# A change to a kernel

A Trainium2 kernel in raw Bass. Each change is traced through the code before it is run; then its result is given, and at the end why.

## The inputs

From the reference program:

~~~python
D_MODEL = 1024
BATCH = 1
SEQ = 512
DEPTH = 1
CHUNK = 64
POOL_WIDTH = D_MODEL // 2
POOL_GROUPS = 4
POOL_GROUP_DIM = POOL_WIDTH // POOL_GROUPS
POOL_WINDOWS = (2, 4, 8, 16)
CONV_WIDTH = D_MODEL // 2
CONV_K = 31
D_FF = 4 * D_MODEL
IN_COLS = POOL_WIDTH + 2 * CONV_WIDTH + 2 * D_MODEL
EPS = 1e-6
NSA_HEADS = 8
NSA_KV_GROUPS = 2
NSA_HPG = NSA_HEADS // NSA_KV_GROUPS
NSA_HEAD_DIM = 64
N_NSA_BRANCH = 3
CMP_LEN = 32
CMP_STRIDE = 16
CMP_HIDDEN = 128
SLC_LEN = 64
SLC_TOPK = 16
WINDOW = 512
Q_BLOCK = 128
FORCE_SCORE = 1.0e4
GLA_HEADS = 4
GLA_DK = 64
GLA_DV = 128
GLA_GATE_RANK = 16
GLA_GATE_TAU = 16.0
GLA_CHUNK = 64
ROPE_THETA = 500000.0
ROPE_DIM = NSA_HEAD_DIM // 4
D_FF_2 = (8 * D_MODEL + 3 * 256 - 1) // (3 * 256) * 256
NEG_INF = -1e30
NSA_Q_COLS = NSA_HEADS * NSA_HEAD_DIM
NSA_KV_COLS = N_NSA_BRANCH * 2 * NSA_KV_GROUPS * NSA_HEAD_DIM
NSA_GATE_COLS = NSA_HEADS * N_NSA_BRANCH
GLA_QK_COLS = GLA_HEADS * GLA_DK
GLA_V_COLS = GLA_HEADS * GLA_DV
def setup_inputs(seed=0):
    out = dict(first_inputs(seed))
    for name, value in second_inputs(seed + 1).items():
        if name != "x":
            out[name + "_2"] = value
    return out
def setup_inputs(seed=0):
    import zlib
    import numpy as np
    out = dict(_drawn_inputs(seed))
    spreads = {}
    factors = {'conv_b': 2.851,
     'conv_ln_b': 5.95,
     'norm_mix_2': 6.48,
     'cmp_pe_k_2': 8.0,
     'cmp_pe_v_2': 38.038,
     'cmp_k_w1_2': 3.97,
     'cmp_k_w2_2': 4.038,
     'gla_gate_b_2': 5.708,
     'gla_norm_2': 8.0,
     'norm_ffn_2': 17.057}
    for name, (base, spread) in spreads.items():
        noise = np.random.default_rng([zlib.crc32(name.encode()), seed]).standard_normal(out[name].shape)
        drawn = base * np.exp(spread * noise) if base else spread * noise
        out[name] = jnp.asarray(drawn.astype(out[name].dtype))
    for name, factor in factors.items():
        out[name] = (out[name] * factor).astype(out[name].dtype)
    return out
~~~

## The kernel

This version passes the check below. Parts that the changes do not touch are left out, as marked.

~~~python
import itertools
import numpy as np
import concourse.bass as bass
from concourse import mybir
from contextlib import ExitStack
P = 128
T = 512
D = 1024
KT = D // P
TT = T // P
POOL_G = 4
CONV_K = 31
# ... lines 13 to 15 left out
SLAB = 256
# ... lines 17 to 21 left out
LEVELS = 7
# ... lines 23 to 40 left out
    def wait(self, eng, back=0):
# ... lines 42 to 77 left out
def build(nc, a, out):
    f32, f32r, bf16 = mybir.dt.float32, mybir.dt.float32r, mybir.dt.bfloat16
    ALU, ACT, AX = mybir.AluOpType, mybir.ActivationFunctionType, mybir.AxisListType
    ADD, SUB, MUL, MAX = ALU.add, ALU.subtract, ALU.mult, ALU.max
    def at(name, shape, dt, kb):
        return nc.alloc_sbuf_tensor_at(name, [P] + shape, dt, offset=16512 + int(kb * KB))
    def f(ap):
        return ap.bitcast(f32)
    XT = at("x_T", [KT, T], f32, 0)
    HHI, HLO = at("h_hi", [KT, T], f32r, 16), at("h_lo", [KT, T], f32r, 32)
    RING = 2
# ... lines 89 to 103 left out
    SB = 105
    SQ = [at(f"sq{i}", [T], f32, SB + 2 * i) for i in range(2)]
    HS = [at(f"h_now{i}", [T], f32, SB + 4 + 2 * i) for i in range(2)]
    SQA, RS, RSTD = (at(n, [T], f32, SB + 8 + 2 * j) for j, n in enumerate(("sq_sum", "root", "rstd")))
    ROOTR, RSTDR = at("root_rows", [P], f32, SB + 10), at("rstd_rows", [P], f32, SB + 10.5)
    R1 = 119.5
# ... lines 110 to 127 left out
    Y = at("y_T", [KT, T], f32, R1 + 66)
# ... lines 129 to 136 left out
    UHI, ULO = at("u_hi", [KT, T], f32r, R1), at("u_lo", [KT, T], f32r, R1 + 16)
    FF = [at(f"f_now{i}", [T], f32, SB + 2 * i) for i in range(2)]
    G = [nc.alloc_psum_tensor(f"gemm{i}", [P, T], f32) for i in range(4)]
    M = [nc.alloc_psum_tensor(f"misc{i}", [P, T], f32) for i in range(4)]
    ctx = ExitStack()
    sems = {}
    def S(name):
        if name not in sems:
            sems[name] = ctx.enter_context(nc.semaphore(name))
        return sems[name]
    raw_ready = [S(f"raw_ready{i}") for i in range(RING)]
    evac = [S(f"evacuated{i}") for i in range(4)]
# ... lines 149 to 155 stand in the diff
    PH, s_at, b_at = {}, 0, 0
    for name, n, bps in [("in", 14, 2), ("pool_out", 2, 4), ("conv_out", 2, 4), ("wo", 4, 2)] + \
            [("up0", 4, 2), ("up1", 4, 2), ("down0", 4, 2), ("up2", 4, 2), ("down1", 4, 2), ("up3", 4, 2),
             ("down2", 4, 2), ("down3", 4, 2)] + \
            [("small", 1, 1), ("gla", 6, 2), ("nsa", 5, 2), ("merge_b", 4, 2), ("merge_a", 4, 2), ("branch2", 4, 4), ("wout", 4, 2),
             *FFN_PHASES]:
        PH[name] = (s_at, n, b_at, bps)
        s_at, b_at = s_at + n, b_at + n * bps
    N_SLABS = s_at
    BLOCKS_BEFORE = []
    for s0, n, b0, bps in PH.values():
        BLOCKS_BEFORE += [b0 + j * bps for j in range(n)]
    BLOCKS_BEFORE.append(b_at)
    PIECES = [4 if PH["nsa"][0] + 3 <= s < PH["nsa"][0] + 5 else 3 if PH["branch2"][0] <= s < PH["branch2"][0] + 4 or s == PH["small"][0] else 2
# ... lines 170 to 176 left out
    def evac_at(m, i=0, per=0):
        return evac[m % 4], m // 4 + 2 + i * (per // 4)
    EARLY = {PH["up0"][0] + 1: 0, PH["up0"][0] + 2: 1, PH["small"][0]: 2}
    SLABS_AT = [3 if s == PH["up0"][0] else 2 if s == PH["small"][0] + 1 else 1 for s in range(N_SLABS)]
    EARLY_RAW, EARLY_HI, EARLY_LO = UPRAW + [SMRAW], UPHI + [SMW], UPLO + [SMW]
    RING_SLABS = [s for s in range(N_SLABS) if s not in EARLY]
    SLOT = {s: r % RING for r, s in enumerate(RING_SLABS)}
# ... lines 184 to 192 left out
    def col(name, j=0, h=False):
        return PV[:, ROW0[name] + j:ROW0[name] + j + 1]
# ... lines 195 to 240 left out
    MXC, SMC, FC = (at(n, [TT * HEADS], f32, R1 + 86 + 0.125 * j) for j, n in enumerate(("cmp_max", "cmp_sum", "cmp_factor")))
# ... lines 242 to 245 left out
    AHI, ALO = at("ffn_in_hi", [8, 4, T // 2], f32r, R1), at("ffn_in_lo", [8, 4, T // 2], f32r, R1 + 32)
    ASUM = at("ffn_in_sums", [4, 4, T // 2], f32, R1 + 48)
    FRAW = [at(f"ffn_raw{i}", [KT, SLAB], f32, kb) for i, kb in enumerate((R1 + 64, 48, 64))]
    FLO_ = [at(f"ffn_lo{i}", [KT, SLAB], f32r, kb) for i, kb in enumerate((R1 + 64, 48, 64))]
    FHI_ = [at(f"ffn_hi{i}", [KT, SLAB], f32r, kb) for i, kb in enumerate((56, 72))]
# ... lines 251 to 257 stand in the diff
    OTK = at("out_tokens", [TT, D], f32, R1)
    XG = at("x_gained", [KT, T], f32, R1 + 16)
    ROOT_TOK, RSTD_TOK = at("out_root", [TT], f32, SB + 12), at("out_rstd", [TT], f32, SB + 12.5)
    SQE = at("end_squares", [2, T], f32, R1 + 82)
    END, HALF = PH["fdown_end"][2], T // 2
# ... lines 263 to 276 left out
    A_OUT_STEP = [n + 2 if n % 8 == 6 else n + 1 for n in BLOCK_STEP]
    H2, F2 = 7 * KT, 4 * KT
    SIDE = [slice(0, HALF), slice(HALF, T)]
# ... lines 280 to 308 stand in the diff
            sp.dma_start(XTOK[:, t, :], a["x"][0, t * P:(t + 1) * P, :]).then_inc(S(f"x_loaded{t}"), 16)
        def load(s, pieces):
            assert len(pieces) == PIECES[s]
            if s in EARLY:
                if s == PH["small"][0]:
                    sp.wait_ge(S("fhi_ready"), 4 * KT)
                else:
                    sp.wait_ge(S("block_full"), PH["wo"][2])
# ... lines 317 to 319 left out
            if s in PREV:
                sp.wait_ge(S("lo_done"), PREV[s] + 1)
            for dst, src in pieces:
                sp.dma_start(dst, src).then_inc(raw_ready[SLOT[s]], 16)
        def halves(s, w, k0, c0, kts=KT):
# ... lines 325 to 357 left out
        s0 = PH["small"][0]
# ... lines 359 to 361 left out
        for j, c0 in enumerate((C2_QG, C2_KG, C2_VG, C2_VG + SLAB, C2_RG, C2_RG + SLAB,
                                C2_KV, C2_KV + SLAB, C2_KV + 2 * SLAB)):
# ... lines 364 to 369 left out
        s0 = PH["merge_b"][0]
# ... lines 371 to 384 left out
        s0 = PH["branch2"][0]
# ... lines 386 to 389 left out
        run("wout", tiles(a["w_out_2"][0]))
# ... lines 391 to 424 left out
    def _(pe):
        def gemm(s, m, kts, col0, hi, lo, ready=None):
            pe.wait_ge(evac[m % 4], m // 4 + 1)
            bank, first = G[m % 4], True
            for n, kt in enumerate(kts):
                if ready:
                    ready(n)
                for w, x in ((hi_of, hi), (hi_of, lo), (lo_of, hi)):
                    last = n == len(kts) - 1 and w is lo_of
                    mm = nc.tensor.matmul(bank[:], w(s)[:, kt, col0:col0 + P], x(n), start=first, stop=last)
                    first = False
            mm.then_inc(S("block_full"), 1)
        def slab(s, hi, lo, kts=range(KT), ready=None):
            pe.wait_ge(S("lo_done"), s + 1)
            for b in range(2):
                gemm(s, BLOCKS_BEFORE[s] + b, kts, P * b, hi, lo, ready if b == 0 else None)
        def h(t):
            return lambda n: t[:, n, :]
# ... lines 443 to 471 left out
        def mean_rows(src, start, stop, bank=M[0]):
            for j in range(TT):
                mm = nc.tensor.matmul(bank[32 * j:32 * j + 32, 0:P], INV[1024][:, 0:32], src[:, j * P:(j + 1) * P], start=start, stop=stop)
            return mm
        def spread_rstd(bank, n):
            pe.wait_ge(S("rows_inverted"), n)
            for j in range(TT):
                mm = nc.tensor.matmul(bank[:, j * P:(j + 1) * P], SEL[:, j:j + 1].broadcast_to([P, P]), RSTDR[:], start=True, stop=True)
            mm.then_inc(S("rstd_spread"), 1)
# ... lines 481 to 496 left out
        nc.tensor.matmul(M[0][:], INV[D][:], DIAG[:].rearrange("p t n -> p (t n)"), start=True, stop=True).then_inc(S("mean_ready"), 1)
# ... lines 498 to 524 left out
        def half_depth(name, j, hi, lo, first=0, count=4):
# ... lines 526 to 637 left out
        pe.wait_ge(S("lo_done"), PH["down3"][0] + 4)
# ... lines 639 to 644 left out
        half_mean(0, SQ[1][:], False, True).then_inc(S("left_mean"), 1)
# ... lines 646 to 656 left out
        s0, _, m0, _ = PH["small"]
# ... lines 658 to 660 left out
        def first_in():
            blocks = [(s0, 0, m0), (s0 + 1, 0, m0 + 1), (s0 + 1, P, m0 + 2)]
            pe.wait_ge(S("lo_done"), s0 + 2)
            for _, _, m in blocks:
                pe.wait_ge(evac[m % 4], m // 4 + 1)
            for half in range(2):
                for k in range(KT):
# ... lines 668 to 675 left out
                    if half == 0 and k == 3:
                        half_mean(1, SQA[:], True, False)
                        pe.wait_ge(S("right_squared"), 1)
                        half_mean(1, SQ[0][:], False, False)
                        pe.wait_ge(S("right_squared"), 2)
                        half_mean(1, SQ[1][:], False, True).then_inc(S("mean_ready"), 1)
                    if half == 0 and k == 5:
                        pe.wait_ge(S("rows_inverted"), 3)
# ... lines 684 to 700 stand in the diff
        for t in range(TT):
            mm = nc.tensor.matmul(b1[:, t * 32:t * 32 + 32], SMALL[64:128, t * P:(t + 1) * P], PAIR32[64:128, :], start=True, stop=True)
        mm.then_inc(S("gates_T"), 1)
# ... lines 704 to 710 stand in the diff
                mm = nc.tensor.transpose(bank[:, t * P:(t + 1) * P], src[:, t * P:(t + 1) * P], IDENT[:])
            mm.then_inc(S(sem), 1)
        def v_head(hd):
            pe.wait_ge(*evac_at(BLOCKS_BEFORE[s0 + 3] + hd))
# ... lines 715 to 722 left out
        def level(l):
# ... lines 724 to 729 left out
            for j in range(2):
                banks = take(2 * j), take(2 * j + 1)
                last = TT // 2 - 1 if l < LEVELS else TT - 1
# ... lines 733 to 740 left out
        def half(j, b, inside=None, at_kt=0):
            s = s0 + j
            m = BLOCKS_BEFORE[s] + b
            if b == 0:
                pe.wait_ge(S("lo_done"), s + 1)
            gemm(s, m, range(KT), P * b, h(HHI), h(HLO), lambda n: inside() if inside and n == at_kt else None)
        def v_branch(i):
            pe.wait_ge(*evac_at(BLOCKS_BEFORE[s0 + 7] + 3 + 2 * i))
# ... lines 749 to 916 left out
        for b in range(mM - 4, mM):
            if b % 4 >= 2:
                pe.wait_ge(*evac_at(b))
# ... lines 920 to 932 left out
        s0, _, b0, _ = PH["branch2"]
        for j in range(4):
            pe.wait_ge(S("lo_done"), s0 + j + 1)
            for b in range(4):
                if j == 0 and b in (1, 2):
                    pe.wait_ge(*evac_at(mM + 5 + b))
                hi, lo = ((OAHI, OALO), (OBHI, OBLO))[b % 2]
# ... lines 940 to 977 stand in the diff
                                          x[:, a_:a_ + 2, k // 2, :], start=k == 0 and n == 0, stop=k == KT - 1 and n == 2)
            mm.then_inc(S("block_full"), 1)
        def down_block(c, j, b):
            f_ = PH[f"fdown_{c}"][0] - SF + j
            m = PH[f"fdown_{c}"][2] + 4 * j + b
            if b == 0:
                pe.wait_ge(S("lo_done"), SPLIT_AT[f_] + 1)
            pe.wait_ge(evac[m % 4], m // 4 + 1)
# ... lines 986 to 992 left out
            mm.then_inc(S("block_full"), 1)
        def last_down(j, b, first, last):
            f_, m = PH["fdown2"][0] - SF + j, PH["fdown2"][2] + 2 * j + b
            if first == 0:
                pe.wait_ge(S("lo_done"), SPLIT_AT[f_] + 1)
                pe.wait_ge(evac[m % 4], m // 4 + 1)
            for n in range(first, last):
                k, (w, x) = n // 3, ((FHI_[f_ % 2], ACTH), (FHI_[f_ % 2], ACTL), (FLO_[f_ % 3], ACTH))[n % 3]
                if j == 0 and n % 3 == 0:
                    pe.wait_ge(S("hlo_ready"), fbase + 16 + k + 1)
# ... lines 1003 to 1023 stand in the diff
                product(w, p)
            for b in range(2):
                up_block(w, b)
            if w in LAST_W[0:4]:
                for j in range(2):
                    for b in range(4):
                        down_block(LAST_W.index(w), j, b)
# ... lines 1031 to 1038 left out
        def end_block(q):
            half, b = q // 2, q % 2
            pe.wait_ge(evac[(END + q) % 4], (END + q) // 4 + 1)
# ... lines 1042 to 1046 left out
            mm.then_inc(S("block_full"), 1)
# ... lines 1048 to 1058 left out
        pe.wait_ge(S("lo_done"), SPLIT_AT[E_SLAB] + 1)
        for q in range(3):
            end_block(q)
        pe.wait_ge(S("x_gained"), KT + 6)
        pe.wait_ge(S("end_gained"), 2)
        pe.wait_ge(*evac_at(END))
        pe.wait_ge(*evac_at(END + 1))
# ... lines 1066 to 1068 left out
        end_mean(0, SQA[:], True, True).then_inc(S("mean_ready"), 1)
# ... lines 1070 to 1089 left out
    def _(act):
        act.dma_start(SETUP[:], a["setup"].rearrange("p (n c) -> p n c", c=P)).then_inc(S("setup_loaded"), 16)
        root = Count(S("root_ready"))
        def split_hi(s):
            if s < N_SLABS:
                act.wait_ge(*raw_full(s))
                if s in PREV:
                    act.wait_ge(S("block_full"), BLOCKS_BEFORE[PREV[s] + 1])
                nc.scalar.activation(part(hi_of(s), s), part(raw_of(s), s), ACT.Copy).then_inc(S("hi_done"), SLABS_AT[s])
        def full(m, i=0, per=0):
            act.wait_ge(S("block_full"), m + 1 + i * per)
# ... lines 1101 to 1202 left out
        s0, _, b0, _ = PH["wo"]
# ... lines 1204 to 1218 left out
        def root_of_rows(n, root=None, bank=M[0]):
            act.wait_ge(S("mean_ready"), n)
            if root:
                act.wait_ge(S("rows_inverted"), root - 1)
            nc.scalar.activation(ROOTR[:], bank[:, 0:P], ACT.Sqrt, bias=EPSB[:]).then_inc(S("rows_rooted"), 1)
# ... lines 1224 to 1260 left out
        def first_copy(j, m, i):
            full(m, i, 4)
            nc.scalar.activation(Y[:, j + 4 * i, :], G[m % 4][:], ACT.Copy).then_inc(evac[m % 4], 1)
        def last_square(base):
            def evacuate(j, m, i):
                act.wait_ge(*evac_at(m, i, 4))
                act.wait_ge(S("sq_added"), base + max(j, 1) + 4 * i)
                nc.scalar.activation(SQ[j % 2][:], Y[:, j + 4 * i, :], ACT.Square).then_inc(S("ysq_ready"), 1)
# ... lines 1269 to 1276 left out
        s0, _, b0, _ = PH["down3"]
        small = PH["small"][0]
        for k in range(KT):
            if k in (0, 2, 4):
                split_hi(s0 + k // 2 + 1)
            if k == 4:
                act.wait_ge(*raw_full(small))
# ... lines 1284 to 1290 left out
            act.wait_ge(*evac_at(b0 + k))
            act.wait_ge(S("sq_added"), KT + max(k, 1))
            nc.scalar.activation(SQ[k % 2][:, cols], Y[:, k, cols], ACT.Square).then_inc(S("ysq_ready"), 1)
        def down_right(b):
            act.wait_ge(S("right_read"), 3 + b)
            act.wait_ge(S("sq_added"), 2 * KT)
            nc.scalar.activation(SQ[b][:, SIDE[1]], Y[:, 6 + b, SIDE[1]], ACT.Square).then_inc(S("right_squared"), 1)
        def u_left(k):
            act.wait_ge(S("x_left"), KT + k + 1)
            nc.scalar.activation(UHI[:, k, SIDE[0]], XT[:, k, SIDE[0]], ACT.Copy, scale=col("norm_mix_2", k)).then_inc(S("u_hi_left"), 1)
# ... lines 1301 to 1308 left out
        act.wait_ge(S("mean_ready"), 4)
        nc.scalar.activation(ROOTR[64:128, :], M[0][64:128, 0:P], ACT.Sqrt, bias=EPSB[64:128]).then_inc(S("rows_rooted"), 1)
        u_left(7)
# ... lines 1312 to 1320 stand in the diff
        s0, _, m0, _ = PH["small"]
        A_, same = nc.scalar.activation, Count(S("scalar_step"))
        def split(j):
            split_hi(s0 + j)
        def copy_out(m, dst, func=ACT.Copy, **kw):
            full(m)
            A_(dst, G[m % 4][:], func, **kw).then_inc(evac[m % 4], 1)
        def copy_mirrored(m, dst):
            full(m)
# ... lines 1330 to 1338 stand in the diff
        act.wait_ge(S("gpsimd_prepared"), 2)
        for j in range(2):
            same.wait(act, 1)
            same.inc(A_(SQ[j][:], SQ[j][:], ACT.Exp, scale=-1.0))
# ... lines 1343 to 1349 stand in the diff
            copy_mirrored(m0 + 5 + hd, VS[hd])
        split(5)
        def v_out(hd):
# ... lines 1353 to 1356 left out
        for hd in range(2):
            copy_mirrored(m0 + 7 + hd, VS[hd])
        split(6)
        def r_out(hd):
            full(m0 + 9 + hd)
            A_(RG[:, hd, :], G[(m0 + 9 + hd) % 4][:], ACT.Tanh, scale=0.5).then_inc(S("r_tanh"), 1)
        def level(l):
            for j in range(2):
# ... lines 1365 to 1370 left out
                A_(SQ[j][:], HS[j][:], ACT.Exp, scale=-1.0 / 16).then_inc(S("decay_ready"), 1)
# ... lines 1372 to 1463 left out
        def scale_probs(step):
            t, q = step // 8, step % 4
            act.wait_ge(S("factor_ready"), step + 1)
            for g in range(2):
                x = PB[q % 2][:, g, 0:(t + 1) * P]
                A_(x, x, ACT.Copy, scale=FS[q % 2][:, g:g + 1]).then_inc(S("probs_scaled"), 1)
# ... lines 1470 to 1493 left out
        s0 = PH["branch2"][0]
        for k in range(KT):
# ... lines 1496 to 1498 left out
            A_(HHI[:, k, :], HS[k % 2][:], ACT.Copy, scale=0.5).then_inc(S("hhi_ready"), 1)
        def x_square(base):
            def evacuate(j, m, i):
                act.wait_ge(*evac_at(m, i, 4))
                act.wait_ge(S("sq_added"), base + max(j, 1) + 4 * i)
                A_(SQ[j % 2][:], XT[:, j + 4 * i, :], ACT.Square).then_inc(S("ysq_ready"), 1)
            return evacuate
        s0, _, b0, _ = PH["wout"]
        last = x_square(2 * KT)
        def hi_space(f_):
            if f_ == 0:
                act.wait_ge(S("lo_done"), PH["wout"][0] + 3)
            elif f_ == 1:
                act.wait_ge(S("block_full"), BLOCKS_BEFORE[PH["wout"][0] + 3])
            else:
# ... lines 1514 to 1523 stand in the diff
        def down_hi(f_):
            if f_ < N_SLABS - SF:
# ... lines 1526 to 1580 stand in the diff
            else:
                down_hi(f_ + 2)
            gate_tanh(w, 0)
            gate_tanh(w, 1)
            if f_ + 2 in W_OF:
                odd_hi(f_ + 2)
            act_hi(w, 0)
            if w in LAST_W[0:4]:
                down_hi(f_ + 3)
# ... lines 1590 to 1594 left out
        s0, _, b0, _ = PH["fdown2"]
        last = x_square(3 * KT)
        for k in range(6):
# ... lines 1598 to 1600 left out
            A_(XG[:, k, :], XT[:, k, :], ACT.Copy, scale=col("norm_final_2", k)).then_inc(S("x_gained"), 1)
        A_(TMP16[:, 0:1], EPSB[:], ACT.Sqrt)
        def end_square(q):
            act.wait_ge(*evac_at(END + q))
            cols = slice(q // 2 * HALF, (q // 2 + 1) * HALF)
            A_(SQE[:, q % 2, cols], XT[:, 6 + q % 2, cols], ACT.Square).then_inc(S("end_squared"), 1)
        def end_root(half):
            act.wait_ge(S("mean_ready"), 7 + half)
            A_(ROOT_TOK[:, 2 * half:2 * half + 2], MEAN_BANKS[half][:, 0:2], ACT.Sqrt, bias=EPSB[:]).then_inc(S("out_rooted"), 1)
        def out_right(half):
            act.wait_ge(S("out_inverted"), half + 1)
            for t in (2 * half, 2 * half + 1):
                act.wait_ge(S("out_T"), OUT_AT[2 * t + 1])
                A_(OTK[:, t, T:2 * T], OUT_BANKS[2 * t + 1][:], ACT.Copy, scale=RSTD_TOK[:, t:t + 1]).then_inc(S("out_right"), 1)
# ... lines 1615 to 1623 left out
    def _(dve):
        V = nc.vector
# ... lines 1626 to 1633 left out
        def split_lo(s):
            if s < N_SLABS:
                dve.wait_ge(S("hi_done"), s + 1)
                V.tensor_tensor(part(lo_of(s), s), part(raw_of(s), s), f(part(hi_of(s), s)), SUB).then_inc(S("lo_done"), SLABS_AT[s])
        def full(m, i=0, per=0):
            dve.wait_ge(S("block_full"), m + 1 + i * per)
# ... lines 1640 to 1776 left out
        def gated(name, k, side):
            m = PH[name][2] + k
            full(m)
            gt = GT[:, k + KT * side, :]
            V.scalar_tensor_tensor(gt, gt, 1.0, G[m % 4][:], ADD, MUL).then_inc(evac[m % 4], 1)
# ... lines 1782 to 1836 left out
        s0, _, b0, _ = PH["wo"]
# ... lines 1838 to 1844 left out
        def invert_rows(n):
            dve.wait_ge(S("rows_rooted"), n)
            V.reciprocal(RSTDR[:], ROOTR[:]).then_inc(S("rows_inverted"), 1)
# ... lines 1848 to 1900 left out
        s0, _, b0, _ = PH["down3"]
        small = PH["small"][0]
# ... lines 1903 to 1910 left out
        def add_left(k):
            full(b0 + k)
            y = Y[:, k, SIDE[0]]
            V.tensor_tensor(y, y, G[(b0 + k) % 4][:, 0:HALF], ADD).then_inc(evac[(b0 + k) % 4], 1)
        def add_right(b):
            dve.wait_ge(S("right_full"), 3 + b)
            y = Y[:, 6 + b, SIDE[1]]
            V.tensor_tensor(y, y, M[2 + b][:, 0:HALF], ADD).then_inc(S("right_read"), 1)
# ... lines 1919 to 1935 left out
        dve.wait_ge(S("rstd_spread"), 3)
# ... lines 1937 to 1941 left out
        x_half(1, KT - 1, KT)
        scaled[0] += KT
# ... lines 1944 to 1952 stand in the diff
            V.scalar_tensor_tensor(dst, G[m % 4][:], by, RSTD[:], MUL, MUL).then_inc(evac[m % 4], 1)
        scaled_out(m0, SMALL[:])
        for k in range(KT):
            V.scalar_tensor_tensor(HN[:, k, :], XT[:, k, :], col("norm_mix_2", k), RSTD[:], MUL, MUL).then_inc(S("hs_ready"), 1)
        for j in range(2):
            scaled_out(m0 + 1 + j, QG[:, j, :], GLA_DK ** -0.5)
# ... lines 1959 to 1965 stand in the diff
            return ap.rearrange("p (c n) -> p c n", n=n)
        dve.wait_ge(read[1], 1)
        V.tensor_scalar(GATES[:], GTH[:], 0.5, 0.5, MUL, ADD)
        dve.wait_ge(S("gpsimd_prepared"), 1)
        for j in range(2):
            dve.wait_ge(S("decay_in"), j + 1)
# ... lines 1972 to 1984 stand in the diff
            dve.wait_ge(S("r_tanh"), hd + 1)
            V.scalar_tensor_tensor(RG[:, hd, :], RG[:, hd, :], 1.0, G[m % 4][:], ADD, MUL).then_inc(evac[m % 4], 1)
        def distance(l):
            n = P >> l if l < LEVELS else P
            at_ = n // 2 - 1 if l < LEVELS else P - 1
            for j in range(2):
# ... lines 1991 to 1994 left out
                V.tensor_tensor(chunks(HS[j][:], n), c, c[:, :, at_:at_ + 1].broadcast_to([P, T // n, n]), SUB).then_inc(S("dd_ready"), 1)
# ... lines 1996 to 2155 left out
        dve.wait_ge(S("lo_done"), PH["branch2"][0] + 1)
        merge("branch2", 4 * KT, 0.5)
        def add_to_x(j, m, i):
            full(m, i, 4)
            x = XT[:, j + 4 * i, :]
            V.tensor_tensor(x, x, G[m % 4][:], ADD).then_inc(evac[m % 4], 1)
        def even_lo(f_):
            dve.wait_ge(S("hi_done"), SPLIT_AT[f_] + 1)
            V.tensor_tensor(upper(FLO_[f_ % 3], 0), upper(FRAW[f_ % 3], 0), f(upper(FHI_[f_ % 2], 0)), SUB).then_inc(S("lo_done"), 1)
        def sums_lo(f_):
            dve.wait_ge(S("hi_done"), SPLIT_AT[f_] + 2)
            V.tensor_tensor(FSUML[W_OF[f_] % 2][:], FSUM[W_OF[f_] % 2][:], f(FSUMH[W_OF[f_] % 2][:]), SUB).then_inc(S("lo_done"), 1)
        def odd_lo(f_):
            dve.wait_ge(S("hi_done"), SPLIT_AT[f_] + 3)
            V.tensor_tensor(upper(FLO_[f_ % 3], 1), upper(FRAW[f_ % 3], 1), f(upper(FHI_[f_ % 2], 1)), SUB).then_inc(S("lo_done"), 1)
        def down_lo(f_):
            if f_ < N_SLABS - SF:
                dve.wait_ge(S("hi_done"), SPLIT_AT[f_] + 1)
                V.tensor_tensor(part(FLO_[f_ % 3], SF + f_), part(FRAW[f_ % 3], SF + f_), f(part(FHI_[f_ % 2], SF + f_)), SUB).then_inc(S("lo_done"), 1)
        def weight_sums(w, half):
            f_ = W_SLAB[w]
            raw, t = FRAW[f_ % 3], FSUM[w % 2]
            b11, b12, b21, b22 = (raw[:, k:KT:2, c:c + P] for k in range(2) for c in (0, P))
            if half == 0:
                dve.wait_ge(*ffn_raw_full(f_))
                step.inc(V.tensor_tensor(t[:, 0, :, :], b12, b11, SUB))
                step.wait(dve)
                V.tensor_tensor(b12, b22, b12, SUB).then_inc(S("summed"), 1)
                step.inc(V.tensor_tensor(t[:, 1, :, :], b22, t[:, 0, :, :], SUB))
            else:
                step.wait(dve)
                V.tensor_tensor(t[:, 2, :, :], b21, t[:, 1, :, :], SUB).then_inc(S("summed"), 1)
        X11, X12, X21, X22 = (XGN[:, b, SIDE[half]] for half in range(2) for b in range(2))
        def input_sums(pair):
            dve.wait_ge(S("x_gained"), 2 * pair + 2)
            s1, s2, s3, s4 = (ASUM[:, n, pair, :] for n in range(4))
            step.inc(V.tensor_tensor(s1, X21, X22, ADD))
            V.tensor_tensor(s3, X11, X21, SUB)
            step.wait(dve)
# ... lines 2195 to 2254 stand in the diff
        def silu(w, b):
            dve.wait_ge(S("ffn_tanh"), 2 * w + b + 1)
            step.inc(V.scalar_tensor_tensor(FGATE[:, b, :], SQ[b][:], 1.0, FGATE[:, b, :], ADD, MUL))
            step.wait(dve)
            step.inc(V.tensor_tensor(FGATE[:, b, :], FGATE[:, b, :], RSTD[:], MUL))
        def gated(w, b):
            m = PH[f"fup{w}"][2] + b
            full(m)
            step.wait(dve)
            V.tensor_tensor(FUP[:, b, :], FGATE[:, b, :], G[m % 4][:], MUL).then_inc(evac[m % 4], 1)
        def act_lo(w, b):
            tile = 2 * w + b
            dve.wait_ge(S("fhi_ready"), F2 + tile + 1)
            V.scalar_tensor_tensor(ACTL[:, tile % KT, :], FUP[:, b, :], 0.5, f(ACTH[:, tile % KT, :]), MUL, SUB).then_inc(S("hlo_ready"), 1)
        def up_lo(f_, half):
            dve.wait_ge(S("hi_done"), SPLIT_AT[f_] + 1)
# ... lines 2271 to 2278 stand in the diff
            up_lo(f_ + 1, 0)
            join_u2(w)
            up_lo(f_ + 1, 1)
            join_u3(w)
# ... lines 2283 to 2300 stand in the diff
                sums_lo(f_ + 2)
                odd_lo(f_ + 2)
            else:
                down_lo(f_ + 2)
            silu(w, 0)
            silu(w, 1)
            gated(w, 0)
            if w in LAST_W[0:4]:
                b0 = PH[f"fdown_{LAST_W.index(w)}"][2]
# ... lines 2310 to 2329 left out
        s0, _, b0, _ = PH["fdown2"]
# ... lines 2331 to 2334 left out
        def end_add(q):
            full(END + q)
            k, cols = 6 + q % 2, slice(q // 2 * HALF, (q // 2 + 1) * HALF)
            V.tensor_tensor(XT[:, k, cols], XT[:, k, cols], GE[q][:, 0:HALF], ADD).then_inc(evac[(END + q) % 4], 1)
            dve.wait_ge(*evac_at(END + q))
            V.tensor_scalar(XG[:, k, cols], XT[:, k, cols], col("norm_final_2", k), None, MUL).then_inc(S("end_gained"), 1)
# ... lines 2341 to 2405 left out
        b0 = PH["wo"][2]
# ... lines 2407 to 2521 left out
~~~

## The check

Each version is built for the chip and then run in the instruction-level simulator with its race detector on. The run must end, and the outputs must be finite and agree with the reference within bounds. A version can fail by a data race, a semaphore race, a deadlock, NaN or inf, wrong values, a read of memory that it has not written, or a refusal by the build. The simulator fills memory that was never written with NaN and refuses most reads of bytes that still belong to an earlier tile. The race detector takes semaphore waits and drains, with what follows from them, as order. Queue order serves between TensorE's matmuls and transposes, except in the row-tile case below; on another engine it does not order a compute instruction's write after an earlier compute instruction's read, whatever the distance. It also counts as data races, when nothing orders them, two engines on one PSUM bank and 32-partition quadrant, reads included; two matmuls from different row tiles of one tiling mode into one bank and quadrant; and two Pool instructions in which different Q7 cores both read or both write the same 16 partitions, the cores being counted from each operand's start partition. A wait on an engine's compute instruction covers its earlier compute instructions. Most reads of SBUF or PSUM bytes last written under another tensor's name are refused, padding included.

## Change 1, to the kernel above

~~~diff
--- before.py
+++ after.py
@@ -149,7 +149,7 @@
     LAST_W = (3, 5, 7, 9, 10)
     FFN_PHASES = []
     for w in range(11):
-        FFN_PHASES += [(f"fgate{w}", 1, 0), (f"fup{w}", 1, 2)]
+        FFN_PHASES += [(f"fgate{w}", 1, 0 if w else 2), (f"fup{w}", 1, 2)]
         if w in LAST_W[0:4]:
             FFN_PHASES.append((f"fdown_{LAST_W.index(w)}", 2, 4))
     FFN_PHASES += [("fdown2", 3, 2), ("fdown_end", 1, 4)]
@@ -251,7 +251,7 @@
     FSUM = [at(f"ffn_sums{i}", [3, 4, P], f32, kb) for i, kb in enumerate((R1 + 72, 80))]
     FSUML = [at(f"ffn_sums_lo{i}", [3, 4, P], f32r, kb) for i, kb in enumerate((R1 + 72, 80))]
     FSUMH = [at(f"ffn_sums_hi{i}", [3, 4, P], f32r, kb) for i, kb in enumerate((R1 + 78, 88))]
-    XGN, FUP = at("x_gained_pair", [2, T], f32, R1 + 84), at("ffn_up", [2, T], f32, R1 + 84)
+    XGN, FUP = at("x_gained_pair", [2, T], f32, R1 + 72), at("ffn_up", [2, T], f32, R1 + 84)
     FGATE = at("ffn_gate", [2, T], f32, SB + 4)
     JP1, JU2, JU3, JU4 = (at(n, [T // 2], f32, kb) for n, kb in (("copy_p1", 86), ("join_u2", 87), ("join_u3", 94), ("join_u4", 95)))
     ACTH, ACTL = at("ffn_act_hi", [KT, T], f32r, 16), at("ffn_act_lo", [KT, T], f32r, 32)
@@ -280,29 +280,29 @@
     FFN_ROOT, FFN_RSTD = 5, 3
     SF, N_W = PH["fgate0"][0], 11
     W_SLAB = [PH[f"fgate{w}"][0] - SF for w in range(N_W)]
-    W_OF = {f_: w for w, f_ in enumerate(W_SLAB)}
+    W_OF = {W_SLAB[w]: w for w in range(1, N_W)}
     SPLIT_AT = [SF + sum(3 if x in W_OF else 1 for x in range(f_)) for f_ in range(N_SLABS - SF + 1)]
+    TILE_HI_AT, SUMS_HI_AT = (1, 2, 3, 4, 6, 7, 9, 10), (5, 8, 11, 12)
     PART_OF = {1: 1, 7: 1, 5: 2, 6: 2, 4: 2, 2: 3, 3: 3}
     LEFT_OF = {1: 0, 2: 2, 4: 3, 5: 4, 6: 5, 7: 6, 3: 7}
     ORDER = (1, 6, 7, 5, 2, 3, 4)
     JOINS = 8
     U2_AT, U3_AT, U4_AT, C22_AT, C11_AT, C12_AT, C21_AT, SCALED_AT = range(1, 9)
     def done_at(w, p):
-        return 7 * w + ORDER.index(p) + 1
+        return 7 * (w - 1) + ORDER.index(p) + 1
     def p_bank(w, p):
         return M[(done_at(w, p) - 1) % 4]
     def p_read(w, p):
-        return (S("copied"), w + 1) if p == 1 else (S("joined"), JOINS * w + {6: U2_AT, 7: U3_AT, 5: C22_AT, 2: C11_AT, 3: C12_AT, 4: C21_AT}[p])
-    MEAN_AT = PH["wout"][2] + 6
-    F_MEAN, F_SPREAD = G[MEAN_AT % 4], G[(MEAN_AT + 1) % 4]
+        return (S("copied"), w) if p == 1 else (S("joined"), JOINS * (w - 1) + {6: U2_AT, 7: U3_AT, 5: C22_AT, 2: C11_AT, 3: C12_AT, 4: C21_AT}[p])
     def slab_done(f_):
-        return (S("products"), 7 * (W_OF[f_] + 1)) if f_ in W_OF else (S("block_full"), BLOCKS_BEFORE[SF + f_ + 1])
+        return (S("products"), 7 * W_OF[f_]) if f_ in W_OF else (S("block_full"), BLOCKS_BEFORE[SF + f_ + 1])
     ffn_raw_ready = [raw_ready[0], raw_ready[1], S("up_raw_ready1")]
     def ffn_raw_full(f_):
         before = 32 if f_ % 3 == 2 else 16 * sum(PIECES[x] for x in RING_SLABS if x < SF and SLOT[x] == f_ % 3)
         return ffn_raw_ready[f_ % 3], before + 32 * (f_ // 3 + 1)
     def upper(t, k):
         return t[:, k % 2:KT:2, :]
+    SPREAD_AT = 5
     @block.sync
     def _(sp):
         for t in range(TT):
@@ -684,17 +684,18 @@
                         pe.wait_ge(S("right_read"), 3)
                         half_spread(1, M[2])
             for k in range(KT):
-                pe.wait_ge(S("x1_squared"), KT + k + 1)
-                mm = mean_rows(Y[:, k, :], k == 0, k == KT - 1)
-            mm.then_inc(S("mean_ready"), 1)
-            for n, (s, c0, m) in enumerate(blocks):
-                if n == 1:
-                    spread_rstd(M[2], 4)
-                for k in range(KT):
-                    pe.wait_ge(S("u_lo_ready"), k + 1)
+                pe.wait_ge(S("u_lo_ready"), k + 1)
+                for s, c0, m in blocks:
                     mm = nc.tensor.matmul(G[m % 4][:], hi_of(s)[:, k, c0:c0 + P], ULO[:, k, :], start=False, stop=k == KT - 1)
-                mm.then_inc(S("block_full"), 1)
+                    if k == KT - 1:
+                        mm.then_inc(S("block_full"), 1)
         first_in()
+        for k in range(KT):
+            pe.wait_ge(S("x1_squared"), KT + k + 1)
+            mm = mean_rows(Y[:, k, :], k == 0, k == KT - 1)
+        mm.then_inc(S("mean_ready"), 1)
+        pe.wait_ge(S("lo_done"), s0 + 3)
+        gemm(s0 + 2, m0 + 3, range(KT), 0, h(UHI), h(ULO), lambda n: spread_rstd(M[2], 4) if n == SPREAD_AT else None)
         pe.wait_ge(*evac_at(m0))
         b1 = take(1)
         pe.wait_ge(S("masks_ready"), 1)
@@ -704,7 +705,7 @@
         for j in range(2):
             rows = slice(32 * j, 32 * j + 32)
             nc.tensor.matmul(take(2 + j)[:], W2G[rows, j * P:(j + 1) * P], SMALL[rows, :], start=True, stop=True).then_inc(S("decay_in"), 1)
-        slab(s0 + 2, h(UHI), h(ULO))
+        gemm(s0 + 2, m0 + 4, range(KT), P, h(UHI), h(ULO))
         slab(s0 + 3, h(HHI), h(HLO), ready=h_ready(hlo))
         def to_tokens(src, bank, sem):
             for t in range(TT):
@@ -940,38 +941,32 @@
                 gemm(s0 + j, b0 + 4 * j + b, range(4 * (b % 2), 4 * (b % 2) + 4), P * (b // 2), h(hi), h(lo))
         run("wout", h(HHI), h(HLO), ready=h_ready(H2 + KT))
         fbase = H2 + 2 * KT
-        done = []
         def right_of(t, tsum, p, pair):
             if p in (5, 6, 4):
                 return tsum[:, (5, 6, 4).index(p), pair, :]
             c0 = P * (p in (7, 3))
             return t[:, 2 * pair + (p in (2, 3)), c0:c0 + P]
-        def product(w, p, first=0, last=4):
+        def product(w, p):
             f_ = W_SLAB[w]
-            if first == 0:
-                pe.wait_ge(S("lo_done"), SPLIT_AT[f_] + PART_OF[p])
-                n = done_at(w, p) - 5
-                if n >= 0:
-                    pe.wait_ge(*p_read(n // 7, ORDER[n % 7]))
+            pe.wait_ge(S("lo_done"), SPLIT_AT[f_] + PART_OF[p])
+            n = done_at(w, p) - 5
+            if n >= 0:
+                pe.wait_ge(*p_read(n // 7 + 1, ORDER[n % 7]))
             bank, a_ = p_bank(w, p), LEFT_OF[p]
-            for pair in range(first, last):
-                if w == 0:
-                    pe.wait_ge(S("ffn_in_part"), 4 * pair + {1: 1, 2: 3}.get(p, 4))
+            for pair in range(4):
                 hi = right_of(FHI_[f_ % 2], FSUMH[w % 2], p, pair)
                 lo = right_of(FLO_[f_ % 3], FSUML[w % 2], p, pair)
                 for n, (w_, x) in enumerate(((hi, AHI), (hi, ALO), (lo, AHI))):
                     mm = nc.tensor.matmul(bank[:, 0:HALF], w_, x[:, a_, pair, :], start=pair == 0 and n == 0,
                                           stop=pair == 3 and n == 2)
-            if last == 4:
-                done.append((w, p))
-                assert done_at(w, p) == len(done)
-                mm.then_inc(S("products"), 1)
-        def up_block(w, b):
+            mm.then_inc(S("products"), 1)
+        def up_block(w, b, between=lambda k: None):
             f_, m = W_SLAB[w] + 1, PH[f"fup{w}"][2] + b
             if b == 0:
                 pe.wait_ge(S("lo_done"), SPLIT_AT[f_] + 1)
             pe.wait_ge(evac[m % 4], m // 4 + 1)
             for k in range(KT):
+                between(k)
                 a_ = 2 * (k % 2)
                 for n, (w_, x) in enumerate(((FHI_[f_ % 2], AHI), (FHI_[f_ % 2], ALO), (FLO_[f_ % 3], AHI))):
                     mm = nc.tensor.matmul(G[m % 4][:].rearrange("p (a n) -> p a n", n=HALF), w_[:, k, P * b:P * b + P],
@@ -1003,21 +998,28 @@
                 mm = nc.tensor.matmul(G[m % 4][:], w[:, k, P * b:P * b + P], x[:, k, :], start=n == 0, stop=n == 17)
             if last == 18:
                 mm.then_inc(S("block_full"), 1)
-        product(0, 1)
-        for p in (6, 7, 5, 2):
-            product(0, p, 0, 3)
-        for p in (6, 7, 5, 2):
-            product(0, p, 3, 4)
-        pe.wait_ge(*evac_at(MEAN_AT))
+        def tile(t, k):
+            return t[:, 2 * (k % 2):2 * (k % 2) + 2, k // 2, :]
+        def first_gate(b, k):
+            m = PH["fgate0"][2] + b
+            for n, (w_, x) in enumerate(((FHI_[0], AHI), (FHI_[0], ALO), (FLO_[0], AHI))):
+                mm = nc.tensor.matmul(G[m % 4][:].rearrange("p (a n) -> p a n", n=HALF), w_[:, k, P * b:P * b + P], tile(x, k),
+                                      start=k == 0 and n == 0, stop=k == KT - 1 and n == 2)
+            return mm
+        pe.wait_ge(S("lo_done"), SPLIT_AT[0] + 1)
+        for b in range(2):
+            pe.wait_ge(evac[(PH["fgate0"][2] + b) % 4], (PH["fgate0"][2] + b) // 4 + 1)
+            for k in range(KT - 1):
+                pe.wait_ge(S("ffn_in_lo"), k + 1)
+                first_gate(b, k)
+        pe.wait_ge(S("ffn_in_lo"), KT)
+        for b in range(2):
+            first_gate(b, KT - 1).then_inc(S("block_full"), 1)
         pe.wait_ge(S("sq_added"), 3 * KT)
-        mean_rows(SQA[:], True, False, F_MEAN)
+        mean_rows(SQA[:], True, False)
         pe.wait_ge(S("ysq_ready"), 2 * KT)
-        mean_rows(SQ[1][:], False, True, F_MEAN).then_inc(S("mean_ready"), 1)
-        product(0, 3)
-        product(0, 4)
-        pe.wait_ge(*evac_at(MEAN_AT + 1))
-        spread_rstd(F_SPREAD, FFN_ROOT)
-        up_block(0, 0)
+        mean_rows(SQ[1][:], False, True).then_inc(S("mean_ready"), 1)
+        up_block(0, 0, lambda k: spread_rstd(M[1], FFN_ROOT) if k == 3 else None)
         up_block(0, 1)
         for w in range(1, N_W):
             for p in ORDER:
@@ -1312,9 +1314,11 @@
         for k in range(KT):
             act.wait_ge(S("x_ready"), KT + k + 1)
             nc.scalar.activation(UHI[:, k, SIDE[1]], XT[:, k, SIDE[1]], ACT.Copy, scale=col("norm_mix_2", k)).then_inc(S("u_hi_ready"), 1)
+        split_hi(PH["small"][0] + 2)
+        for k in range(KT):
             nc.scalar.activation(Y[:, k, :], XT[:, k, :], ACT.Square).then_inc(S("x1_squared"), 1)
-        split_hi(PH["small"][0] + 2)
         root_of_rows(5)
+        split_hi(PH["small"][0] + 3)
         act.wait_ge(S("rstd_spread"), 4)
         nc.scalar.activation(RSTD[:], M[2][:], ACT.Copy).then_inc(S("mlp_rstd"), 1)
         h_hi(KT)
@@ -1330,9 +1334,9 @@
             to, by_chunk = (x.rearrange("p (c n) -> p c n", n=P) for x in (dst[:], G[m % 4][:]))
             A_(to[:, 0:TT:2, :], by_chunk[:, 0:TT:2, :], ACT.Copy)
             A_(to[:, 1:TT:2, ::-1], by_chunk[:, 1:TT:2, :], ACT.Copy).then_inc(evac[m % 4], 1)
-        split(3)
         act.wait_ge(S("gates_T"), 1)
         A_(GTH[:], M[1][:, 0:TT * 32].rearrange("p (t n) -> p t n", n=32)[:, :, 0:24], ACT.Tanh, scale=0.5).then_inc(read[1], 1)
+        split(4)
         for j in range(2):
             act.wait_ge(read[2 + j], 1)
             same.inc(A_(SQ[j][:], QL[:, j, :], ACT.Abs))
@@ -1343,7 +1347,6 @@
         for j in range(2):
             same.wait(act, 1 - j)
             A_(HS[j][:], SQ[j][:], ACT.Ln, bias=ONEB[:]).then_inc(S("softplus_ready"), 1)
-        split(4)
         act.wait_ge(*evac_at(m0 + 3))
         act.wait_ge(*evac_at(m0 + 4))
         for hd in range(2):
@@ -1514,10 +1517,10 @@
                 act.wait_ge(*slab_done(f_ - 2))
         def even_hi(f_):
             hi_space(f_)
-            act.wait_ge(S("summed"), 2 * W_OF[f_] + 1)
+            act.wait_ge(S("summed"), 2 * W_OF[f_] - 1)
             A_(upper(FHI_[f_ % 2], 0), upper(FRAW[f_ % 3], 0), ACT.Copy).then_inc(S("hi_done"), 1)
         def sums_hi(f_):
-            act.wait_ge(S("summed"), 2 * W_OF[f_] + 2)
+            act.wait_ge(S("summed"), 2 * W_OF[f_])
             A_(FSUMH[W_OF[f_] % 2][:], FSUM[W_OF[f_] % 2][:], ACT.Copy).then_inc(S("hi_done"), 1)
         def odd_hi(f_):
             A_(upper(FHI_[f_ % 2], 1), upper(FRAW[f_ % 3], 1), ACT.Copy).then_inc(S("hi_done"), 1)
@@ -1526,55 +1529,63 @@
                 hi_space(f_)
                 act.wait_ge(*ffn_raw_full(f_))
                 A_(part(FHI_[f_ % 2], SF + f_), part(FRAW[f_ % 3], SF + f_), ACT.Copy).then_inc(S("hi_done"), 1)
+        def gained(tile):
+            if tile >= 2:
+                act.wait_ge(S("ffn_in_part"), tile // 2)
+            A_(XGN[:, tile % 2, :], XT[:, tile, :], ACT.Copy, scale=col("norm_ffn_2", tile)).then_inc(S("x_gained"), 1)
+        def input_sums_hi(pair):
+            act.wait_ge(S("ffn_in_part"), pair + 1)
+            A_(AHI[:, 4:8, pair, :], ASUM[:, :, pair, :], ACT.Copy).then_inc(S("ffn_in_hi"), 1)
         for k in range(KT):
-            pair = k // 2
             if k in (0, 2, 4):
                 split_hi(s0 + k // 2 + 1)
-            if k == 4:
-                even_hi(0)
-            if k == 5:
-                sums_hi(0)
-                odd_hi(0)
+            if k == 6:
+                down_hi(0)
             if k == KT - 1:
                 A_(TMP16[:, 0:1], EPSB[:], ACT.Sqrt)
                 down_hi(1)
             act.wait_ge(*evac_at(b0 + k))
-            if k >= 2:
-                act.wait_ge(S("ffn_in_part"), 4 * (pair - 1) + 3)
-            A_(XGN[:, k % 2, :], XT[:, k, :], ACT.Copy, scale=col("norm_ffn_2", k)).then_inc(S("x_gained"), 1)
-            act.wait_ge(S("x_gained"), k + 1)
-            if k % 2 == 0:
-                A_(AHI[:, 0:2, pair, :], XGN[:, 0, :].rearrange("p (a n) -> p a n", n=HALF), ACT.Copy).then_inc(S("ffn_in_hi"), 1)
-                last(k, b0 + k, 0)
-            else:
-                A_(AHI[:, 2:4, pair, :], XGN[:, 1, :].rearrange("p (a n) -> p a n", n=HALF), ACT.Copy).then_inc(S("ffn_in_hi"), 1)
-                if k < KT - 1:
-                    last(k, b0 + k, 0)
-                act.wait_ge(S("ffn_in_part"), 4 * pair + 2)
-                A_(AHI[:, 4:8, pair, :], ASUM[:, :, pair, :], ACT.Copy).then_inc(S("ffn_in_hi"), 1)
-        last(KT - 1, b0 + KT - 1, 0)
+            A_(AHI[:, 2 * (k % 2):2 * (k % 2) + 2, k // 2, :], XT[:, k, :].rearrange("p (a n) -> p a n", n=HALF), ACT.Copy,
+               scale=col("norm_ffn_2", k)).then_inc(S("ffn_in_hi"), 1)
+            last(k, b0 + k, 0)
+            if k in (2, 4):
+                gained(k - 2)
+                gained(k - 1)
+            if k in (3, 5):
+                input_sums_hi((k - 3) // 2)
+        gained(4)
+        gained(5)
+        root_of_rows(6, FFN_ROOT)
+        act.wait_ge(S("rstd_spread"), FFN_ROOT)
+        A_(RSTD[:], M[1][:], ACT.Copy).then_inc(S("mlp_rstd"), 1)
         def copy_p1(w):
             act.wait_ge(S("products"), done_at(w, 1))
-            if w:
-                act.wait_ge(S("joined"), JOINS * (w - 1) + C11_AT)
+            if w > 1:
+                act.wait_ge(S("joined"), JOINS * (w - 2) + C11_AT)
             A_(JP1[:], p_bank(w, 1)[:, 0:HALF], ACT.Copy).then_inc(S("copied"), 1)
         def gate_tanh(w, b):
-            act.wait_ge(S("joined"), JOINS * w + SCALED_AT)
+            act.wait_ge(S("joined"), JOINS * (w - 1) + SCALED_AT)
             A_(SQ[b][:], FGATE[:, b, :], ACT.Tanh, scale=0.5).then_inc(S("ffn_tanh"), 1)
         def act_hi(w, b):
             act.wait_ge(*evac_at(PH[f"fup{w}"][2] + b))
             A_(ACTH[:, (2 * w + b) % KT, :], FUP[:, b, :], ACT.Copy, scale=0.5).then_inc(S("fhi_ready"), 1)
-        copy_p1(0)
-        root_of_rows(6, FFN_ROOT, F_MEAN)
-        act.wait_ge(S("rstd_spread"), FFN_ROOT)
-        A_(RSTD[:], F_SPREAD[:], ACT.Copy).then_inc(S("mlp_rstd"), 1)
-        for w in range(N_W):
+        for b in range(2):
+            act.wait_ge(*evac_at(PH["fgate0"][2] + b))
+            A_(SQ[b][:], FGATE[:, b, :], ACT.Tanh, scale=0.5).then_inc(S("ffn_tanh"), 1)
+            input_sums_hi(2 + b)
+            if b == 0:
+                gained(6)
+                gained(7)
+        even_hi(2)
+        sums_hi(2)
+        odd_hi(2)
+        act_hi(0, 0)
+        for w in range(1, N_W):
             f_ = W_SLAB[w]
-            if w:
-                down_hi(f_ + 1)
-                copy_p1(w)
-                if w - 1 not in LAST_W:
-                    act_hi(w - 1, 1)
+            down_hi(f_ + 1)
+            copy_p1(w)
+            if w - 1 not in LAST_W:
+                act_hi(w - 1, 1)
             if f_ + 2 in W_OF:
                 even_hi(f_ + 2)
                 sums_hi(f_ + 2)
@@ -1944,9 +1955,10 @@
         for k in range(KT):
             dve.wait_ge(S("u_hi_ready"), k + 1)
             V.scalar_tensor_tensor(ULO[:, k, :], XT[:, k, :], col("norm_mix_2", k), f(UHI[:, k, :]), MUL, SUB).then_inc(S("u_lo_ready"), 1)
-        invert_rows(4)
         s0, _, m0, _ = PH["small"]
         split_lo(s0 + 2)
+        invert_rows(4)
+        split_lo(s0 + 3)
         dve.wait_ge(S("mlp_rstd"), 2)
         def scaled_out(m, dst, by=1.0):
             full(m)
@@ -1959,7 +1971,6 @@
         for k in range(KT):
             dve.wait_ge(S("hhi_ready"), 3 * KT + k + 1)
             V.tensor_tensor(HLO[:, k, :], HN[:, k, :], f(HHI[:, k, :]), SUB).then_inc(S("hlo_ready"), 1)
-        split_lo(s0 + 3)
         def split(j):
             split_lo(s0 + j)
         def chunks(ap, n=P):
@@ -1972,13 +1983,14 @@
             V.tensor_scalar(QL[:, j, :], M[2 + j][:], col("gla_gate_b_2", j), None, ADD).then_inc(read[2 + j], 1)
         for j in range(2):
             scaled_out(m0 + 3 + j, KG[:, j, :])
+        split(4)
         dve.wait_ge(S("gla_consts"), 32)
         for j in range(2):
             dve.wait_ge(S("softplus_ready"), j + 1)
             step.inc(V.scalar_tensor_tensor(QL[:, j, :], QL[:, j, :], 0.0, HS[j][:], ALU.min, SUB))
             step.wait(dve)
             V.tensor_tensor_scan(CUM[:, j, :], RESET[:], QL[:, j, :], 0.0, MUL, ADD).then_inc(S("cum_ready"), 1)
-        for j in range(4, 7):
+        for j in range(5, 7):
             split(j)
         def r_gate(hd):
             m = m0 + 9 + hd
@@ -2195,60 +2207,55 @@
             step.inc(V.tensor_tensor(s2, s1, X11, SUB))
             step.wait(dve)
             V.tensor_tensor(s4, X12, s2, SUB).then_inc(S("ffn_in_part"), 1)
-        def input_lo(pair, n):
-            dve.wait_ge(S("ffn_in_hi"), 3 * pair + n + 1)
-            if n == 0:
-                V.tensor_tensor(ALO[:, 0:2, pair, :], XGN[:, 0, :].rearrange("p (a n) -> p a n", n=HALF),
-                                f(AHI[:, 0:2, pair, :]), SUB).then_inc(S("ffn_in_part"), 1)
-            elif n == 1:
-                V.tensor_tensor(ALO[:, 2:4, pair, :], XGN[:, 1, :].rearrange("p (a n) -> p a n", n=HALF),
-                                f(AHI[:, 2:4, pair, :]), SUB).then_inc(S("ffn_in_part"), 1)
-            else:
-                V.tensor_tensor(ALO[:, 4:8, pair, :], ASUM[:, :, pair, :], f(AHI[:, 4:8, pair, :]), SUB).then_inc(S("ffn_in_part"), 1)
+        def input_sums_lo(pair):
+            dve.wait_ge(S("ffn_in_hi"), SUMS_HI_AT[pair])
+            V.tensor_tensor(ALO[:, 4:8, pair, :], ASUM[:, :, pair, :], f(AHI[:, 4:8, pair, :]), SUB)
+        def ffn_in_lo(k):
+            dve.wait_ge(S("ffn_in_hi"), TILE_HI_AT[k])
+            a_ = slice(2 * (k % 2), 2 * (k % 2) + 2)
+            V.scalar_tensor_tensor(ALO[:, a_, k // 2, :], XT[:, k, :].rearrange("p (a n) -> p a n", n=HALF), col("norm_ffn_2", k),
+                                   f(AHI[:, a_, k // 2, :]), MUL, SUB).then_inc(S("ffn_in_lo"), 1)
         s0, _, b0, _ = PH["wout"]
         for k in range(KT):
+            if k:
+                ffn_in_lo(k - 1)
             if k in (0, 2, 4):
                 split_lo(s0 + k // 2 + 1)
-            if k == 3:
-                weight_sums(0, 0)
-                weight_sums(0, 1)
-            if k == 4:
-                even_lo(0)
-            if k == 5:
-                sums_lo(0)
-                odd_lo(0)
+            if k == 6:
+                down_lo(0)
+            if k == KT - 1:
+                down_lo(1)
             add_to_x(k, b0 + k, 0)
-            if k % 2 == 0:
-                input_lo(k // 2, 0)
-            else:
-                input_sums(k // 2)
-                input_lo(k // 2, 1)
-                input_lo(k // 2, 2)
+            if k in (3, 5):
+                input_sums((k - 3) // 2)
+            if k in (4, 6):
+                input_sums_lo((k - 4) // 2)
+        ffn_in_lo(KT - 1)
+        input_sums(2)
+        invert_rows(FFN_ROOT)
         fbase = H2 + 2 * KT
         def join(w, p, out_, added):
             dve.wait_ge(S("products"), done_at(w, p))
             V.tensor_tensor(out_, added, p_bank(w, p)[:, 0:HALF], ADD).then_inc(S("joined"), 1)
         def join_u2(w):
-            dve.wait_ge(S("copied"), w + 1)
+            dve.wait_ge(S("copied"), w)
             join(w, 6, JU2[:], JP1[:])
         def join_u3(w):
-            dve.wait_ge(S("joined"), JOINS * w + U2_AT)
+            dve.wait_ge(S("joined"), JOINS * (w - 1) + U2_AT)
             join(w, 7, JU3[:], JU2[:])
         def join_u4_c22(w):
             join(w, 5, JU4[:], JU2[:])
-            dve.wait_ge(S("joined"), JOINS * w + U3_AT)
+            dve.wait_ge(S("joined"), JOINS * (w - 1) + U3_AT)
             join(w, 5, FGATE[:, 1, SIDE[1]], JU3[:])
         def join_c11(w):
             join(w, 2, FGATE[:, 0, SIDE[0]], JP1[:])
         def join_c12(w):
-            dve.wait_ge(S("joined"), JOINS * w + U4_AT)
+            dve.wait_ge(S("joined"), JOINS * (w - 1) + U4_AT)
             join(w, 3, FGATE[:, 1, SIDE[0]], JU4[:])
         def join_c21(w):
             join(w, 4, FGATE[:, 0, SIDE[1]], JU3[:])
         def scale(w):
-            if w == 0:
-                dve.wait_ge(S("mlp_rstd"), FFN_RSTD)
-            dve.wait_ge(S("joined"), JOINS * w + C21_AT)
+            dve.wait_ge(S("joined"), JOINS * (w - 1) + C21_AT)
             for b in range(2):
                 ins = V.tensor_tensor(FGATE[:, b, :], FGATE[:, b, :], RSTD[:], MUL)
             ins.then_inc(S("joined"), 1)
@@ -2271,8 +2278,24 @@
             ins = V.tensor_tensor(upper(FLO_[f_ % 3], half), upper(FRAW[f_ % 3], half), f(upper(FHI_[f_ % 2], half)), SUB)
             if half:
                 ins.then_inc(S("lo_done"), 1)
-        for w in range(N_W):
-            f_, open_ = W_SLAB[w], w and w - 1 not in LAST_W
+        dve.wait_ge(S("mlp_rstd"), FFN_RSTD)
+        for b in range(2):
+            m = PH["fgate0"][2] + b
+            full(m)
+            V.tensor_tensor(FGATE[:, b, :], G[m % 4][:], RSTD[:], MUL).then_inc(evac[m % 4], 1)
+        input_sums_lo(2)
+        input_sums(3)
+        weight_sums(1, 0)
+        weight_sums(1, 1)
+        input_sums_lo(3)
+        silu(0, 0)
+        silu(0, 1)
+        even_lo(2)
+        sums_lo(2)
+        odd_lo(2)
+        gated(0, 0)
+        for w in range(1, N_W):
+            f_, open_ = W_SLAB[w], w - 1 not in LAST_W
             if open_:
                 gated(w - 1, 1)
                 act_lo(w - 1, 0)
@@ -2283,18 +2306,13 @@
             if open_:
                 act_lo(w - 1, 1)
             join_u4_c22(w)
-            if w and f_ + 2 in W_OF:
+            if f_ + 2 in W_OF:
                 weight_sums(w + 1, 0)
             join_c11(w)
-            if w == 0:
-                invert_rows(FFN_ROOT)
             join_c12(w)
-            if w and f_ + 2 in W_OF:
+            if f_ + 2 in W_OF:
                 weight_sums(w + 1, 1)
             join_c21(w)
-            if w == 0:
-                weight_sums(1, 0)
-                weight_sums(1, 1)
             scale(w)
             if f_ + 2 in W_OF:
                 even_lo(f_ + 2)
~~~

### Trace

1. Hunks in order.
- `FFN_PHASES`: fgate0 goes from 0 to 2 blocks, so G-bank numbering after it shifts by 2.
- `XGN` moves from R1+84 to R1+72, 4 KiB.
- Constants: `W_OF` loses w=0; `done_at`, `p_read`, `slab_done` are rebased; `TILE_HI_AT`, `SUMS_HI_AT`, `SPREAD_AT` are new.
- PE, small phase: means follow `first_in`; block m0+3 moves forward with the spread into M[2] inside it; m0+4 comes later.
- PE, FFN: w=0 is a plain product (`first_gate`); mean goes to M[0], spread to M[1] inside `up_block(0,0)`.
- ACT: slab splits s0+2, s0+3, s0+4 earlier; wout loop rewritten; `gained`, `input_sums_hi` new.
- DVE: matching split moves, semaphore `ffn_in_lo` new, wout loop rewritten, w loops start at 1.

2. Small phase, hi/lo order. ACT splits s0+2, s0+3, then 4, 5, 6; DVE splits s0+2, s0+3, `split(4)`, then `range(5, 7)`. Each slab occurs once and ascending, so `hi_done` and `lo_done` still name slabs.

3. Does the spread inside block m0+3 form a cycle? PE at n=5 waits `rows_inverted` 4. DVE reaches `invert_rows(4)` after `split_lo(s0+2)`, which needs ACT's `split_hi(s0+2)`, now before the squares. ACT's `root_of_rows(5)` needs `mean_ready` 5, issued by PE before the gemm. The gemm itself needs `lo_done` s0+3, from that same `split_lo(s0+2)`. ACT's `split_hi(s0+3)` needs the blocks through s0+3's buffer predecessor; if that is s0+1, it is block_full m0+3, which `first_in` supplies. No cycle.

4. Does `split(4)` close one? With predecessor s0+2 it needs block_full m0+5. PE reaches m0+4 after `evac_at(m0)`, the gates and the decay matmuls. DVE evacuates m0 after `mlp_rstd` 2, which ACT supplies before. DVE's own `split(4)` stands after `scaled_out(m0 + 3 + j)` and before the softplus waits; ACT's stands before its `read[2 + j]` waits. DVE does the QL writes earlier than its split. It closes.

5. wout loop, `ffn_in_hi` values. ACT: k=0..3 give 1,2,3,4; `input_sums_hi(0)` at k=3 gives 5; k=4,5 give 6,7; sums(1) gives 8; k=6,7 give 9,10; sums(2), sums(3) give 11,12. `TILE_HI_AT` = (1,2,3,4,6,7,9,10) and `SUMS_HI_AT` = (5,8,11,12) agree.

6. wout loop, deadlock by hand.
- k=2: ACT waits evac b0+2, then `gained(0)`, `gained(1)`: x_gained 2.
- k=3: DVE adds tile 3, `input_sums(0)` waits 2, `ffn_in_part` 1; ACT `input_sums_hi(0)` waits 1.
- k=4: ACT `gained(2)`, `gained(3)` wait 1; DVE `input_sums_lo(0)` waits 5.
- k=5: `input_sums(1)` waits x_gained 4; `ffn_in_part` 2.
- k=6: ACT `down_hi(0)` before its evac wait; DVE `down_lo(0)` waits hi_done SF+1 before adding tile 6. ACT's previous wait is `ffn_in_part` 2, already given.
- k=7: ACT's `down_hi(1)` needs six wout blocks and not tile 7. DVE `down_lo(1)` waits SF+2.
- After: `gained(4)`, `gained(5)` wait 2; `input_sums(2)` waits 6 and gives 3.
Nothing cycles.

7. The first gate. fgate0 holds b0+8, b0+9; PE waits the evacuations of b0+4, b0+5. It reads AHI/ALO tile k after `ffn_in_lo` k+1, whose DVE writer waited for ACT's AHI. `tile(x, k)` takes slots 2(k%2) and up at pair k//2, the same places ACT and DVE write. Weights: `lo_done` SPLIT_AT[0]+1 = SF+1. `start` falls only on k=0, n=0 of each bank, and the two groups use separate banks. Increments come at b=0 then b=1, so block_full matches.

8. Mean and spread. `mean_rows` goes to M[0], ACT roots it after mean_ready 6, DVE inverts at rows_rooted 5, PE spreads to M[1] at k=3 of fup0's first block. DVE reaches `invert_rows(FFN_ROOT)` before any wait on fup. Blocks b0+10, b0+11 need evacuations of b0+6, b0+7, done in the loop. Product (1,1) reuses M[0] and the next M[1] without a bank wait, since n<0. Are ACT's reads ordered? Product waits `lo_done` from `even_lo(2)`, which DVE issues after `mlp_rstd` 3, ACT's M[1] copy. Closed.

9. After the mean. DVE evacuates both gates to FGATE times RSTD. ACT takes tanh into SQ[b]; SQ[1]'s PE read and SQ[0]'s pool read precede the mean, which precedes RSTD. ACT then `input_sums_hi(2)` (part 3), `gained(6)`, `gained(7)`; DVE `input_sums_lo(2)` waits 11, `input_sums(3)` waits x_gained 8, gives part 4. ACT's `input_sums_hi(3)` then gives 12. `silu(0,b)` waits `ffn_tanh` 1, 2 and applies the second RSTD, which the unnormalised up product needs. Values agree.

10. `input_sums_lo` lost its increment. PE's products read ALO[4:8] after `lo_done` from `even_lo(2)`, later on DVE; a wait on an engine's compute instruction covers its earlier compute instructions. AHI[4:8] follows through DVE's wait for 12. ASUM and ALO[4:8] coincide (R1+48), and each lo write waits for ACT's read.

11. XGN at R1+72..76 overlaps FSUM[0] (R1+72..78). FRAW[0] ends at R1+72. FSUM[0] is first written by `weight_sums(2, 0)` in trip w=1. DVE queue order does not order that write after the reads in `input_sums(3)`, but DVE has waited for ffn_in_hi 12, which follows part 4. Closed. The old kernel wrote FSUM[0] there at k=3, so the place was free after b0+2's add; ACT now writes after `evac_at(b0+2)`. Older tenants and any pool reads are left out.

12. Rebased counts. w=1: summed 1, 2; `even_hi(2)` waits 1, `sums_hi(2)` 2. `hi_space(2)` waits slab_done(0), now block_full through b0+9. done_at(1,1)=1; copied 1; joined base 0. For w=2, n=3 gives p_read(1, ORDER[3]). w=10 ends at done 70, slab_done 70. SPLIT_AT[2]=SF+2, [3]=SF+5 match increments 1,1,3.

13. FGATE overwrite in w=1: `join_u4_c22(1)` follows `act_lo(0,1)`, which waits ACT's `act_hi(0,1)`, which waits `gated(0,1)`'s evac. Ordered.

14. END moves by 2, so its banks rotate. Printed uses take `(END + q) % 4`; GE, MEAN_BANKS and OUT_BANKS are defined in lines left out.

15. Weighing: no fault found in printed lines. The riskiest new access is ACT's write of XGN over the later FSUM[0]; `dve.wait_ge(S("ffn_in_hi"), SUMS_HI_AT[pair])` with value 12 closes its far side. The rotated end banks are a residual risk. The forecast is a pass.

Verdict before the run: it passes the check (chance of passing: 80 in 100).

### Result

The version failed with a semaphore race.

~~~text
SemaphoreRace: Activation (I-10117) waits for semaphore $100 raw_ready0 >= 1344, which can be met by SP (I-503) (incremented it to 1328), SP (I-504) (incremented it to 1344) and also by SP (I-506) (incremented it to 1360), SP (I-507) (incremented it to 1376): on hardware the wait may pass after either.
~~~

## Trying a fix

On `raw_ready0`, Activation waits for 1344. SP's I-503/I-504 reach 1328/1344 and I-506/I-507 reach 1360/1376. Counting ring pieces gives 84, thus 1344, after wout's slab s0+3 (likely, a list line being cut); the next pair loads FFN slab 0. So the wait is `split_hi(s0 + k // 2 + 1)` at k=4, and slab 0's pieces may land before that slab's. Before change 1, DVE's `weight_sums(0, 0)` at k=3 waited for 1376, and ACT's wait on `ffn_in_part` put the k=4 wait behind it. Removing that call removed the order; `down_hi(0)` waits for 1376 only at k=6. A repair can put all four increments before the 1344 wait. ACT's own wait does that without touching SP's left-out order.

~~~diff
--- before.py
+++ after.py
@@ -1538,4 +1538,6 @@
             A_(AHI[:, 4:8, pair, :], ASUM[:, :, pair, :], ACT.Copy).then_inc(S("ffn_in_hi"), 1)
         for k in range(KT):
+            if k == 4:
+                act.wait_ge(*ffn_raw_full(0))
             if k in (0, 2, 4):
                 split_hi(s0 + k // 2 + 1)
~~~

At k=4 ACT first waits for 1376, which counts both loads, so the 1344 wait can no longer be met early. Slab 3's load should follow slab 0's products, after both waits. DVE waited for the same load at k=3 in the passing kernel, so no cycle is expected. The remaining risks are second faults: older tenants under the moved `XGN`, which DVE's early wait may also have guarded, and the rotated end banks. A pass is more likely than not. Chance of passing: 82 in 100.

The patched version passed the check.

The run confirms that the added wait removes the race; no chip ran the patched version. It cures the fault, but ties the k=4 split to FFN slab 0's load, giving up the overlap that the change had opened. The forecast's "slab 0's products" is wrong: with w=0 out of `W_OF`, `slab_done(0)` counts `block_full`. That FFN slab 3's load waits for it was a guess at left-out lines, as was the piece count.

## Why change 1 failed

An increment that a wait for at least a count did not count is safe when it is ordered after the wait, and also when it is ordered after the increments that the wait counted; it can race only when it is ordered after neither. Here `ffn_raw_ready[0]` is also `raw_ready[0]`, FFN slab 0's increments are ordered after neither, and after the change no earlier wait covers all four increments. What protected the old k == 4 wait was `dve.wait_ge(*ffn_raw_full(f_))` ahead of `add_to_x(3)`. A chip could be harmed as well: the Trainium skill's DMA page says that two DMAs in flight sharing a semaphore can fill the count early, leaving stale data for ACT to split (not run).

The trace in hindsight. The forecast of a pass was wrong. No step visited the `raw_ready` semaphores. Step 6 walked the `wout` loop for deadlock only, and passed `down_hi(0)` without its `act.wait_ge(*ffn_raw_full(f_))`. Step 1 never listed the removed `weight_sums(0, 0)` with the wait it carried. It was assumed that moving the first consumer of FFN slab 0 from k == 3 on DVE to k == 6 on ACT changed no ordering elsewhere.

The printed `RING_SLABS`, `SLOT` and `ffn_raw_ready` show the shared semaphore. Following the evacuation of b0 + 3 back to the deleted DVE wait would have shown what used to order ACT's wait. Step 11 used the old k == 3 call to argue that `FSUM[0]` was free, yet did not ask what else that call ordered. The counts in steps 5 and 12 hold.

To carry over. When a change deletes or delays a consumer's wait on a DMA semaphore, list every other wait on that semaphore and check each increment that it does not count: it must be ordered after that wait or after the increments that the wait counts, unless an earlier wait already covers the counted and the uncounted ones together. Pay special attention where one ring hands its semaphore to another.
